# Opening q and k projections of the first mixer rewritten as one interleaved loop with pinned issue order for loads, splits and statistics

A Trainium2 kernel in Tile, reviewed for correctness before it was run.

## The reference

~~~python
import math
import jax, jax.numpy as jnp
from jax import lax
import numpy as np
D_MODEL = 2048
BATCH = 1
SEQ = 256
DEPTH = 2
CHUNK = 64
Q_BLOCK = 128
N_A_LAYERS = DEPTH // 2
N_B_LAYERS = DEPTH - N_A_LAYERS
HEAD_DIM = 128
A_HEADS = D_MODEL // (2 * HEAD_DIM)
A_QK_WIDTH = A_HEADS * 2 * HEAD_DIM
A_V_WIDTH = A_HEADS * 2 * HEAD_DIM
B_HEADS = D_MODEL // HEAD_DIM
B_WIDTH = B_HEADS * HEAD_DIM
ROT_DIM = HEAD_DIM // 4
ROPE_THETA = 500000.0
D_FF = 256 * ((8 * D_MODEL // 3 + 255) // 256)
CONV_WIDTH = 3
EPS = 1e-6
kernel_name = 'yoco_diffattn_stickbreaking_convffn'
def _rmsnorm(x, g):
    xf = x.astype(jnp.float32)
    y = xf * lax.rsqrt(jnp.mean(xf * xf, axis=-1, keepdims=True) + EPS)
    return (y * g.astype(jnp.float32)).astype(x.dtype)
def _rotary_tables(positions):
    inv_freq = ROPE_THETA ** (-jnp.arange(0, ROT_DIM, 2, dtype=jnp.float32) / ROT_DIM)
    ang = positions.astype(jnp.float32)[..., None] * inv_freq
    return jnp.cos(ang), jnp.sin(ang)
def _apply_partial_rotary(x, cos, sin):
    cos = cos[:, :, None, None, :]
    sin = sin[:, :, None, None, :]
    half = ROT_DIM // 2
    xr = x[..., :ROT_DIM].astype(jnp.float32)
    x1, x2 = xr[..., :half], xr[..., half:]
    rot = jnp.concatenate([x1 * cos - x2 * sin, x2 * cos + x1 * sin], axis=-1).astype(x.dtype)
    return jnp.concatenate([rot, x[..., ROT_DIM:]], axis=-1)
def _diff_attention(xn, w_qkv, q_g, k_g, lq1, lk1, lq2, lk2, subln_g, w_o, cos, sin, lambda_init):
    b, s, _ = xn.shape
    qkv = xn @ w_qkv
    q = qkv[..., :A_QK_WIDTH].reshape(b, s, A_HEADS, 2, HEAD_DIM)
    k = qkv[..., A_QK_WIDTH:2 * A_QK_WIDTH].reshape(b, s, A_HEADS, 2, HEAD_DIM)
    v = qkv[..., 2 * A_QK_WIDTH:].reshape(b, s, A_HEADS, 2 * HEAD_DIM)
    q = _apply_partial_rotary(_rmsnorm(q, q_g), cos, sin)
    k = _apply_partial_rotary(_rmsnorm(k, k_g), cos, sin)
    f32 = jnp.float32
    lam = (jnp.exp(jnp.sum(lq1.astype(f32) * lk1.astype(f32)))
           - jnp.exp(jnp.sum(lq2.astype(f32) * lk2.astype(f32))) + lambda_init)
    scale = HEAD_DIM ** -0.5
    outs = []
    for i0 in range(0, s, Q_BLOCK):
        kend = i0 + Q_BLOCK
        sc = jnp.einsum('bqhcd,bkhcd->bhcqk', q[:, i0:kend], k[:, :kend],
                        preferred_element_type=f32) * scale
        q_chunk = (i0 + jnp.arange(Q_BLOCK)) // CHUNK
        k_chunk = jnp.arange(kend) // CHUNK
        mask = k_chunk[None, :] <= q_chunk[:, None]
        p = jax.nn.softmax(jnp.where(mask, sc, -jnp.inf), axis=-1)
        w = p[:, :, 0] - lam * p[:, :, 1]
        outs.append(jnp.einsum('bhqk,bkhe->bqhe', w.astype(v.dtype), v[:, :kend]))
    o = jnp.concatenate(outs, axis=1)
    o = _rmsnorm(o, subln_g) * (1.0 - lambda_init)
    return o.reshape(b, s, A_V_WIDTH) @ w_o
def _stick_breaking(xn, w_q, k, v, w_o):
    b, s, _ = xn.shape
    q = (xn @ w_q).reshape(b, s, B_HEADS, HEAD_DIM)
    scale = HEAD_DIM ** -0.5
    outs = []
    for i0 in range(0, s, Q_BLOCK):
        kend = i0 + Q_BLOCK
        z = jnp.einsum('bqhd,bkhd->bhqk', q[:, i0:kend], k[:, :kend],
                       preferred_element_type=jnp.float32) * scale
        q_pos = i0 + jnp.arange(Q_BLOCK)
        k_pos = jnp.arange(kend)
        mask = k_pos[None, :] < q_pos[:, None]
        log_keep = jnp.where(mask, -jax.nn.softplus(z), 0.0)
        between = lax.cumsum(log_keep, axis=3, reverse=True) - log_keep
        log_a = jax.nn.log_sigmoid(z) + between
        a = jnp.where(mask, jnp.exp(log_a), 0.0)
        outs.append(jnp.einsum('bhqk,bkhd->bqhd', a.astype(v.dtype), v[:, :kend]))
    o = jnp.concatenate(outs, axis=1)
    return o.reshape(b, s, B_WIDTH) @ w_o
def _conv_ffn(xn, w_up, conv_w, conv_b, w_down):
    up = xn @ w_up
    u, g = up[..., :D_FF], up[..., D_FF:]
    g = lax.conv_general_dilated(g, conv_w[:, None, :], window_strides=(1,),
                                 padding=[(CONV_WIDTH - 1, 0)],
                                 dimension_numbers=('NWC', 'WIO', 'NWC'),
                                 feature_group_count=D_FF) + conv_b
    return (jax.nn.silu(g) * u) @ w_down
def setup_inputs(seed: int = 0) -> dict:
    key = jax.random.key(seed)
    ks = jax.random.split(key, 24)
    f32 = jnp.float32
    def nrm(k, shape, scale):
        return jax.random.normal(k, shape, f32) * scale
    def gain(k, shape):
        return 1.0 + 0.02 * jax.random.normal(k, shape, f32)
    x = jax.random.normal(ks[0], (BATCH, SEQ, D_MODEL), f32)
    offsets = jax.random.randint(ks[1], (BATCH, 1), 0, 64) * CHUNK
    positions = (offsets + jnp.arange(SEQ, dtype=jnp.int32)[None, :]).astype(jnp.int32)
    return {
        'x': x,
        'positions': positions,
        'attn_norm_g': gain(ks[2], (DEPTH, D_MODEL)),
        'ffn_norm_g': gain(ks[3], (DEPTH, D_MODEL)),
        'a_w_qkv': nrm(ks[4], (N_A_LAYERS, D_MODEL, 2 * A_QK_WIDTH + A_V_WIDTH), D_MODEL ** -0.5),
        'a_q_norm_g': gain(ks[5], (N_A_LAYERS, HEAD_DIM)),
        'a_k_norm_g': gain(ks[6], (N_A_LAYERS, HEAD_DIM)),
        'a_lambda_q1': nrm(ks[7], (N_A_LAYERS, HEAD_DIM), 0.1),
        'a_lambda_k1': nrm(ks[8], (N_A_LAYERS, HEAD_DIM), 0.1),
        'a_lambda_q2': nrm(ks[9], (N_A_LAYERS, HEAD_DIM), 0.1),
        'a_lambda_k2': nrm(ks[10], (N_A_LAYERS, HEAD_DIM), 0.1),
        'a_subln_g': gain(ks[11], (N_A_LAYERS, 2 * HEAD_DIM)),
        'a_w_o': nrm(ks[12], (N_A_LAYERS, A_V_WIDTH, D_MODEL), A_V_WIDTH ** -0.5),
        'kv_norm_g': gain(ks[13], (D_MODEL,)),
        'b_w_kv': nrm(ks[14], (D_MODEL, 2 * B_WIDTH), D_MODEL ** -0.5),
        'b_w_q': nrm(ks[15], (N_B_LAYERS, D_MODEL, B_WIDTH), D_MODEL ** -0.5),
        'b_w_o': nrm(ks[16], (N_B_LAYERS, B_WIDTH, D_MODEL), B_WIDTH ** -0.5),
        'ffn_w_up': nrm(ks[17], (DEPTH, D_MODEL, 2 * D_FF), D_MODEL ** -0.5),
        'ffn_conv_w': nrm(ks[18], (DEPTH, CONV_WIDTH, D_FF), CONV_WIDTH ** -0.5),
        'ffn_conv_b': nrm(ks[19], (DEPTH, D_FF), 0.01),
        'ffn_w_down': nrm(ks[20], (DEPTH, D_FF, D_MODEL), D_FF ** -0.5),
    }
def reference(x, positions, attn_norm_g, ffn_norm_g, a_w_qkv, a_q_norm_g, a_k_norm_g,
              a_lambda_q1, a_lambda_k1, a_lambda_q2, a_lambda_k2, a_subln_g, a_w_o,
              kv_norm_g, b_w_kv, b_w_q, b_w_o, ffn_w_up, ffn_conv_w, ffn_conv_b, ffn_w_down):
    cos, sin = _rotary_tables(positions)
    b, s, _ = x.shape
    h = x
    k_shared = None
    v_shared = None
    for layer in range(DEPTH):
        if layer < N_A_LAYERS:
            lambda_init = 0.8 - 0.6 * math.exp(-0.3 * layer)
            xn = _rmsnorm(h, attn_norm_g[layer])
            h = h + _diff_attention(xn, a_w_qkv[layer], a_q_norm_g[layer], a_k_norm_g[layer],
                                    a_lambda_q1[layer], a_lambda_k1[layer],
                                    a_lambda_q2[layer], a_lambda_k2[layer],
                                    a_subln_g[layer], a_w_o[layer], cos, sin, lambda_init)
        else:
            if layer == N_A_LAYERS:
                kv = _rmsnorm(h, kv_norm_g) @ b_w_kv
                k_shared = kv[..., :B_WIDTH].reshape(b, s, B_HEADS, HEAD_DIM)
                v_shared = kv[..., B_WIDTH:].reshape(b, s, B_HEADS, HEAD_DIM)
            j = layer - N_A_LAYERS
            xn = _rmsnorm(h, attn_norm_g[layer])
            h = h + _stick_breaking(xn, b_w_q[j], k_shared, v_shared, b_w_o[j])
        h = h + _conv_ffn(_rmsnorm(h, ffn_norm_g[layer]), ffn_w_up[layer], ffn_conv_w[layer],
                          ffn_conv_b[layer], ffn_w_down[layer])
    return h
_drawn_inputs = setup_inputs
def setup_inputs(seed=0):
    import zlib
    import numpy as np
    out = dict(_drawn_inputs(seed))
    spreads = {}
    factors = {'ffn_norm_g': 3.372,
     'a_q_norm_g': 3.36,
     'a_k_norm_g': 3.701,
     'a_subln_g': 3.715,
     'kv_norm_g': 16.48,
     'ffn_conv_b': 8.0}
    for name, (base, spread) in spreads.items():
        noise = np.random.default_rng([zlib.crc32(name.encode()), seed]).standard_normal(out[name].shape)
        drawn = base * np.exp(spread * noise) if base else spread * noise
        out[name] = __import__('jax').numpy.asarray(drawn.astype(out[name].dtype))
    for name, factor in factors.items():
        out[name] = (out[name] * factor).astype(out[name].dtype)
    return out
~~~

## The kernel before

This version passed the check below.

~~~python
import math
from contextlib import ExitStack, contextmanager
import numpy as np
import concourse.bass as bass
import concourse.tile as tile
from concourse import mybir
from concourse.masks import make_identity
from concourse._compat import with_exitstack
F32 = mybir.dt.float32
F32R = mybir.dt.float32r
I32 = mybir.dt.int32
AF = mybir.ActivationFunctionType
ALU = mybir.AluOpType
AX = mybir.AxisListType
P = 128
S = 256
NT = S // P
D = 2048
KT = D // P
DFF = 5632
CB = 512
NB = D // CB
KC = 2
KD = 4
HD = 128
EPS = 1e-6
SCALE = HD ** -0.5
LAMBDA_INIT = 0.8 - 0.6 * math.exp(0.0)
INV_FREQ = (np.float64(500000.0) ** (-np.arange(0, 32, 2) / 32)).astype(np.float32)
NEG = -1e30
HT_SHIFT = 128
def _two_pi_parts():
    rest, parts = 2.0 * math.pi, []
    for _ in range(3):
        m, e = math.frexp(rest)
        part = math.ldexp(math.floor(math.ldexp(m, 12)), e - 12)
        parts.append(part)
        rest -= part
    return parts + [float(np.float32(rest))]
@with_exitstack
def kernel_body(
    ctx: ExitStack,
    tc: tile.TileContext,
    x, x_t, positions, columns, vectors, a_w_qkv, a_w_o, b_w_kv, b_w_q, b_w_o,
    ffn_w_up0, ffn_w_up1, ffn_w_down0, ffn_w_down1, out,
):
    nc = tc.nc
    PSUM = bass.MemoryType.PSUM
    vec, act, pool, pe = nc.vector, nc.scalar, nc.gpsimd, nc.tensor
    const = ctx.enter_context(tc.tile_pool(name="const", bufs=1))
    wraw = ctx.enter_context(tc.tile_pool(name="wraw", bufs=3))
    wsplit = ctx.enter_context(tc.tile_pool(name="wsplit", bufs=4))
    xpool = ctx.enter_context(tc.tile_pool(name="xpool", bufs=2))
    small = ctx.enter_context(tc.tile_pool(name="small", bufs=2))
    ps_acc = ctx.enter_context(tc.tile_pool(name="ps_acc", bufs=2, space=PSUM))
    ps_misc = ctx.enter_context(tc.tile_pool(name="ps_misc", bufs=2, space=PSUM))
    turn = {"acc": [ps_acc], "misc": [ps_misc], "acc_n": 0, "misc_n": 0}
    @contextmanager
    def banks(name, use):
        with tc.tile_pool(name=f"ps_{name}", bufs=1 if use == "acc" else 2, space=PSUM) as extra:
            old = turn[use]
            turn[use] = old * 2 + [extra] * (1 if use == "acc" else 2)
            yield
            turn[use] = old
    def bank_tile(use, shape, name):
        pools = turn[use]
        turn[use + "_n"] += 1
        return pools[turn[use + "_n"] % len(pools)].tile(shape, F32, tag=use, name=name)
    NF = DFF // P
    cols = const.tile([P, 5 * KT + 8 * NF + 2], F32, name="cols")
    act.dma_start(cols[:, :5 * KT], columns[:, :5 * KT])
    G_A, G_F0, G_KV, G_Q, G_F1 = (cols[:, i * KT:(i + 1) * KT] for i in range(5))
    ccols = [cols[:, 5 * KT + 4 * NF * l:5 * KT + 4 * NF * (l + 1)] for l in range(2)]
    h = const.tile([P, NT, D], F32, name="h")
    ident = const.tile([P, P], F32, name="ident")
    make_identity(nc, ident)
    ones = const.tile([P, P], F32, name="ones")
    pool.memset(ones, 1.0)
    nones_f = const.tile([P, P], F32, name="nones_f")
    pool.memset(nones_f, -1.0)
    ntri_f = const.tile([P, P], F32, name="ntri_f")
    pool.affine_select(out=ntri_f, in_=nones_f, pattern=[[-1, P]], compare_op=ALU.is_ge, fill=0.0,
                       base=0, channel_multiplier=1)
    nones = const.tile([P, P], F32R, name="nones")
    vec.tensor_copy(nones, nones_f)
    ntri = const.tile([P, P], F32R, name="ntri")
    vec.tensor_copy(ntri, ntri_f)
    mhalf = const.tile([P, 8], F32, name="mhalf")
    pool.memset(mhalf, -0.5)
    halfpi = const.tile([P, 1], F32, name="halfpi")
    pool.memset(halfpi, math.pi / 2)
    wake = const.tile([P, 1], F32, name="wake")
    act.activation(wake, halfpi, AF.Square)
    def misc(shape, name):
        t = bank_tile("misc", [P, CB], name)
        n = int(np.prod(shape))
        v = t[:, :n]
        if len(shape) == 2:
            v = v.rearrange("p (a b) -> p a b", a=shape[0])
        return v
    last, los = {}, {}
    def stream(name, src, nk, gain=None, pieces=lambda k0: (KD,), before=None):
        for k0 in range(0, nk, KD):
            raw = wraw.tile([P, KD, CB], F32, tag="raw", name=f"raw_{name}_{k0}")
            i = 0
            for n in pieces(k0):
                if before:
                    before(k0 + i, n)
                part = slice(i, i + n)
                last["dma"] = nc.sync.dma_start(raw[:, part, :], src[k0 // KD, :, part, :])
                i += n
            for i in range(0, KD, KC):
                nm = f"{name}_{k0 + i}"
                hi = wsplit.tile([P, KC, CB], F32R, tag="whi", name=f"whi_{nm}")
                lo = wsplit.tile([P, KC, CB], F32R, tag="wlo", name=f"wlo_{nm}")
                if gain is None and len(pieces(k0)) == KD:
                    for j in range(KC):
                        act.copy(hi[:, j, :], raw[:, i + j, :])
                        vec.tensor_tensor(lo[:, j, :], raw[:, i + j, :], hi[:, j, :].bitcast(F32), ALU.subtract)
                elif gain is None:
                    act.copy(hi, raw[:, i:i + KC, :])
                    los[f"{name}_{k0 + i}"] = vec.tensor_tensor(lo, raw[:, i:i + KC, :], hi.bitcast(F32),
                                                                ALU.subtract)
                else:
                    for j in range(KC):
                        k = k0 + i + j
                        g = gain[:, k:k + 1]
                        act.activation(hi[:, j, :], raw[:, i + j, :], AF.Copy, scale=g)
                        vec.scalar_tensor_tensor(lo[:, j, :], raw[:, i + j, :], g, hi[:, j, :].bitcast(F32),
                                                 ALU.mult, ALU.subtract)
                yield k0 + i, hi, lo
    def gemm_tok(name, xt, nk, src, gain=None, pieces=lambda k0: (KD,), before=None, tok_first=False):
        acc = bank_tile("acc", [P, NT, CB], f"acc_{name}")
        def products(k, t, hi, lo):
            xh = xt[:, k, t * P:(t + 1) * P]
            xl = xt[:, k, S + t * P:S + (t + 1) * P]
            pe.matmul(acc[:, t, :], xh, hi, start=k == 0, stop=False)
            pe.matmul(acc[:, t, :], xh, lo, start=False, stop=False)
            pe.matmul(acc[:, t, :], xl, hi, start=False, stop=k == nk - 1)
        steps = ((k0 + j, hi[:, j, :], lo[:, j, :])
                 for k0, hi, lo in stream(name, src, nk, gain, pieces, before) for j in range(KC))
        if tok_first:
            steps = list(steps)
            for t in range(NT):
                for k, hi, lo in steps:
                    products(k, t, hi, lo)
        else:
            for k, hi, lo in steps:
                for t in range(NT):
                    products(k, t, hi, lo)
        return acc
    def gemm_feat(name, xt, src, pairs, gain=None):
        accs = [bank_tile("acc", [P, 2, CB], f"acc_{name}_{i}") for i in range(len(pairs))]
        for k0, hi, lo in stream(name, src, KT, gain):
            for acc, pair in zip(accs, pairs):
                for m, c in enumerate(pair):
                    for j in range(KC):
                        k = k0 + j
                        pe.matmul(acc[:, m, :], hi[:, j, c * P:(c + 1) * P], xt[:, k, :],
                                  start=k == 0, stop=k == KT - 1, skip_group_check=True)
                        pe.matmul(acc[:, m, :S], lo[:, j, c * P:(c + 1) * P], xt[:, k, :S],
                                  start=False, stop=k == KT - 1, skip_group_check=True)
        return accs
    ss_of = {}
    def stats_block(name, b):
        if name not in ss_of:
            ss_of[name] = small.tile([P, NT, NB], F32, tag="ss", name=f"ss_{name}")
        for t in range(NT):
            junk = small.tile([P, CB], F32, tag="junk", name=f"junk_{name}{b}{t}")
            act.activation(junk, h[:, t, b * CB:(b + 1) * CB], AF.Square,
                           accum_out=ss_of[name][:, t, b:b + 1])
    def xT_block(xt, name, b, gain):
        for i in range(CB // P // 2):
            pt = misc([2, S], f"pt_{name}_{b}_{i}")
            for m in range(2):
                k = b * (CB // P) + 2 * i + m
                for t in range(NT):
                    pe.transpose(pt[:, m, t * P:(t + 1) * P], h[:, t, k * P:(k + 1) * P], ident)
            k = b * (CB // P) + 2 * i
            if gain is None:
                act.copy(xt[:, k:k + 2, :S], pt)
                vec.tensor_tensor(xt[:, k:k + 2, S:], pt, xt[:, k:k + 2, :S].bitcast(F32), ALU.subtract)
            else:
                for m in range(2):
                    g = gain[:, k + m:k + m + 1]
                    act.activation(xt[:, k + m, :S], pt[:, m, :], AF.Copy, scale=g)
                    vec.scalar_tensor_tensor(xt[:, k + m, S:], pt[:, m, :], g,
                                             xt[:, k + m, :S].bitcast(F32), ALU.mult, ALU.subtract)
    def inv_rms(name, ss, n, width):
        ms = small.tile([P, n], F32, tag="ms", name=f"ms_{name}")
        vec.tensor_scalar(ms, ss, 1.0 / width, EPS, ALU.mult, ALU.add)
        r = small.tile([P, n], F32, tag="rinv", name=f"rinv_{name}", bufs=4)
        pool.tensor_tensor(r, ms, mhalf[:, :n], ALU.pow)
        return r
    def token_factor(name):
        tot = small.tile([P, NT], F32, tag="tot", name=f"tot_{name}")
        vec.tensor_reduce(tot, ss_of[name], AX.X, ALU.add)
        ms = small.tile([P, NT], F32, tag="ms", name=f"ms_{name}")
        vec.tensor_scalar(ms, tot, 1.0 / D, EPS, ALU.mult, ALU.add)
        rs = small.tile([P, NT], F32, tag="rs", name=f"rs_{name}")
        pool.tensor_tensor(rs, ms, mhalf[:, :NT], ALU.pow)
        return rs
    def norm_factor(name):
        rs = token_factor(name)
        pt = misc([S], f"pt_rs_{name}")
        for t in range(NT):
            diag = small.tile([P, P], F32, tag="diag", name=f"diag_{name}{t}")
            vec.tensor_scalar(diag, ident, rs[:, t:t + 1], None, ALU.mult)
            pe.matmul(pt[:, t * P:(t + 1) * P], ones, diag, start=t == 0, stop=t == NT - 1,
                      skip_group_check=True)
        rb = small.tile([P, S], F32, tag="rsb", name=f"rsb_{name}")
        act.copy(rb, pt)
        return rs, rb
    PAD = P
    def shifted(pool, tag, name, k, shift):
        t = pool.tile([P, k * 2 * S + PAD], F32R, tag=tag, name=name)
        o = shift // 4
        return t[:, o:o + k * 2 * S].rearrange("p (k s) -> p k s", k=k)
    def new_xt(name):
        return xpool.tile([P, KT, 2 * S], F32R, tag="xt", name=name)
    def ffn(l, xt, rb, then):
        up, dn = ((ffn_w_up0, ffn_w_down0), (ffn_w_up1, ffn_w_down1))[l]
        cc = ccols[l]
        groups, f = [], 0
        for n in (4, 4, 4, 4, 4, 2):
            groups.append((f, n))
            f += n
        assert f * 256 == DFF
        with tc.tile_pool(name=f"ffn{l}", bufs=2) as fp:
            def up_group(gi):
                b0, n = groups[gi]
                hT = shifted(fp, "hT", f"hT{l}_{gi}", 8, HT_SHIFT)
                for b in range(b0, b0 + n):
                    accs = gemm_feat(f"up{l}_{b}", xt, up[b], [(0, 2), (1, 3)])
                    for i, acc in enumerate(accs):
                        ft = 2 * b + i
                        r = 2 * (b - b0) + i
                        nm = f"{l}_{ft}"
                        side = fp.tile([P, 2, S], F32, tag="side", name=f"side{nm}")
                        act.copy(side, acc[:, :, S:])
                        ug = fp.tile([P, 2, S], F32, tag="ug", name=f"ug{nm}")
                        vec.tensor_tensor(ug, acc[:, :, :S], side, ALU.add)
                        un = fp.tile([P, 2, S], F32, tag="un", name=f"un{nm}")
                        pool.tensor_tensor(un, ug, rb.unsqueeze(1).broadcast_to([P, 2, S]), ALU.mult)
                        gn = un[:, 1, :]
                        cv = fp.tile([P, S], F32, tag="cv", name=f"cv{nm}")
                        w = lambda j: cc[:, j * NF + ft:j * NF + ft + 1]
                        act.activation(cv, gn, AF.Identity, scale=w(2), bias=w(3))
                        vec.scalar_tensor_tensor(cv[:, 1:], gn[:, :S - 1], w(1), cv[:, 1:], ALU.mult, ALU.add)
                        vec.scalar_tensor_tensor(cv[:, 2:], gn[:, :S - 2], w(0), cv[:, 2:], ALU.mult, ALU.add)
                        sg = fp.tile([P, S], F32, tag="sg", name=f"sg{nm}")
                        act.activation(sg, cv, AF.Silu)
                        hh = fp.tile([P, S], F32, tag="hh", name=f"hh{nm}")
                        vec.tensor_tensor(hh, sg, un[:, 0, :], ALU.mult)
                        act.copy(hT[:, r, :S], hh)
                        vec.tensor_tensor(hT[:, r, S:], hh, hT[:, r, :S].bitcast(F32), ALU.subtract)
                return hT
            def down_group(gi, hT):
                b0, n = groups[gi]
                for c in range(NB):
                    end = l == 1 and gi == len(groups) - 1 and c == NB - 1
                    acc = gemm_tok(f"dn{l}_{gi}_{c}", hT, 2 * n, dn[c, b0 // 2:(b0 + n) // 2], tok_first=end)
                    for t in range(NT) if end else (slice(0, NT),):
                        hs = h[:, t, c * CB:(c + 1) * CB]
                        vec.tensor_tensor(hs, acc[:, t, :], hs, ALU.add)
                        if gi == len(groups) - 1:
                            then(c, t)
            prev = up_group(0)
            for gi in range(1, len(groups)):
                cur = up_group(gi)
                down_group(gi - 1, prev)
                prev = cur
            down_group(len(groups) - 1, prev)
    def project_out(name, xt, w, then):
        for c in range(NB):
            acc = gemm_tok(f"{name}_{c}", xt, KT, w[c])
            hs = h[:, :, c * CB:(c + 1) * CB]
            vec.tensor_tensor(hs, acc, hs, ALU.add)
            then(c)
    mixer_a = ExitStack()
    mixer_a.enter_context(banks("a", "misc"))
    warm = misc([P], "warm")
    for i in range(9):
        pe.matmul(warm, nones_f, nones_f, start=i == 0, stop=i == 8)
    xa = new_xt("xa")
    x_raw = xpool.tile([P, KT, S], F32, tag="xt", name="x_raw")
    def load_x(k0, n):
        src = x_raw[:, k0:k0 + n, :]
        (act if k0 == 0 else nc.sync).dma_start(src, x_t[:, k0:k0 + n, :])
        for j in range(n):
            k = k0 + j
            g = G_A[:, k:k + 1]
            act.activation(xa[:, k, :S], src[:, j, :], AF.Copy, scale=g)
            vec.scalar_tensor_tensor(xa[:, k, S:], src[:, j, :], g, xa[:, k, :S].bitcast(F32),
                                     ALU.mult, ALU.subtract)
    def first_pieces(k0):
        return (1, 1, 1, 1) if k0 == 0 else (2, 2) if k0 == KD else (KD,)
    acc_q0 = gemm_tok("q0", xa, KT, a_w_qkv[0], pieces=first_pieces, before=load_x)
    x_v = x.rearrange("(t p) d -> p t d", p=P)
    def load_h(k0, n):
        if k0 == 0:
            return
        c = slice((k0 - n) * P, k0 * P)
        with tc.issue_after(last["dma"].ins):
            nc.sync.dma_start(h[:, :, c], x_v[:, :, c])
    acc_k0 = gemm_tok("k0", xa, KT, a_w_qkv[NB], before=load_h)
    load_h(KT, KD)
    with tc.issue_after(last["dma"].ins):
        nc.sync.dma_start(cols[:, 5 * KT:], columns[:, 5 * KT:])
    k0_lo = los[f"k0_{KD}"]
    for b in range(NB):
        stats_block("xa", b)
    rs_a = token_factor("xa")
    oa = new_xt("oa")
    with tc.tile_pool(name="mixa", bufs=2) as ap, tc.tile_pool(name="mixa1", bufs=1) as ap1:
        with tc.issue_after(k0_lo.ins):
            pos_i = ap1.tile([P, NT], I32, name="pos_i")
            pool.dma_start(pos_i, positions)
            pos = ap1.tile([P, NT], F32, name="pos")
            vec.tensor_copy(pos, pos_i)
            freq = ap1.tile([P, 16], F32, name="freq")
            for i, f in enumerate(INV_FREQ):
                pool.memset(freq[:, i:i + 1], float(f))
            ang = ap1.tile([P, NT, 16], F32, name="ang")
            for t in range(NT):
                vec.tensor_scalar(ang[:, t, :], freq, pos[:, t:t + 1], None, ALU.mult)
            parts = _two_pi_parts()
            for rnd in range(2):
                q = ap1.tile([P, NT, 16], F32, name=f"turns{rnd}")
                vec.tensor_scalar(q, ang, 1.0 / (2.0 * math.pi), None, ALU.mult)
                qi = ap1.tile([P, NT, 16], I32, name=f"turns_i{rnd}")
                vec.tensor_copy(qi, q)
                n = ap1.tile([P, NT, 16], F32, name=f"turns_n{rnd}")
                vec.tensor_copy(n, qi)
                nh = ap1.tile([P, NT, 16], F32R, name=f"turns_h{rnd}")
                vec.tensor_copy(nh, n)
                nl = ap1.tile([P, NT, 16], F32, name=f"turns_l{rnd}")
                vec.tensor_tensor(nl, n, nh.bitcast(F32), ALU.subtract)
                for part in parts:
                    for m in (nh.bitcast(F32), nl):
                        nxt = ap1.tile([P, NT, 16], F32, name="ang_next", tag="ang_next", bufs=2)
                        vec.scalar_tensor_tensor(nxt, m, -part, ang, ALU.mult, ALU.add)
                        ang = nxt
            over = ap1.tile([P, NT, 16], F32, name="over")
            under = ap1.tile([P, NT, 16], F32, name="under")
            vec.tensor_scalar(over, ang, math.pi, -2.0 * math.pi, ALU.is_gt, ALU.mult)
            vec.tensor_scalar(under, ang, -math.pi, 2.0 * math.pi, ALU.is_lt, ALU.mult)
            red = ap1.tile([P, NT, 16], F32, name="red")
            vec.tensor_tensor(red, ang, over, ALU.add)
            vec.tensor_tensor(red, red, under, ALU.add)
            vec.tensor_scalar(red, red, 3.1415925, -3.1415925, ALU.min, ALU.max)
            mag = ap1.tile([P, NT, 16], F32, name="mag")
            act.activation(mag, red, AF.Abs)
            cos2 = ap1.tile([P, NT, 2, 16], F32, name="cos2")
            sin2 = ap1.tile([P, NT, 2, 16], F32, name="sin2")
            for i in range(2):
                act.activation(cos2[:, :, i, :], mag, AF.Sin, scale=-1.0, bias=halfpi)
            act.activation(sin2[:, :, 1, :], red, AF.Sin)
            vec.tensor_scalar(sin2[:, :, 0, :], sin2[:, :, 1, :], -1.0, None, ALU.mult)
            vecs = ap1.tile([P, 6, HD], F32, name="vecs")
            pool.dma_start(vecs, vectors.rearrange("v d -> (v d)").partition_broadcast(P))
            gq, gk = vecs[:, 4, :], vecs[:, 5, :]
            lp = ap1.tile([P, 2, HD], F32, name="lam_p")
            vec.tensor_tensor(lp, vecs[:, 0:2, :], vecs[:, 2:4, :], ALU.mult)
            ex = ap1.tile([P, 2], F32, name="lam_e")
            vec.tensor_reduce(ex, lp, AX.X, ALU.add)
            act.activation(ex, ex, AF.Exp)
            lam = ap1.tile([P, 1], F32, name="lam")
            vec.tensor_tensor(lam, ex[:, 0:1], ex[:, 1:2], ALU.subtract)
            vec.tensor_scalar(lam, lam, LAMBDA_INIT, None, ALU.add)
            subg = ap1.tile([P, 2], F32, name="subg")
            vec.tensor_scalar(subg, cols[:, 5 * KT + 8 * NF:], 1.0 - LAMBDA_INIT, None, ALU.mult)
        def normed_T(name, acc, gain):
            rot = []
            for t in range(NT):
                nm = f"{name}{t}"
                qs = ap.tile([P, 4, HD], F32, tag="qs", name=f"qs_{nm}")
                act.activation(qs.rearrange("p a b -> p (a b)"), acc[:, t, :], AF.Copy, scale=rs_a[:, t:t + 1])
                sq = ap.tile([P, 4, HD], F32, tag="sq", name=f"sq_{nm}")
                pool.tensor_tensor(sq, qs, qs, ALU.mult)
                ss = ap.tile([P, 4], F32, tag="qss", name=f"qss_{nm}")
                vec.tensor_reduce(ss, sq, AX.X, ALU.add)
                r = inv_rms(nm, ss, 4, HD)
                qn = ap.tile([P, 4, HD], F32, tag="qn", name=f"qn_{nm}")
                for i in range(4):
                    vec.scalar_tensor_tensor(qn[:, i, :], qs[:, i, :], r[:, i:i + 1], gain, ALU.mult, ALU.mult)
                c = cos2[:, t, :, :].rearrange("p a b -> p (a b)").unsqueeze(1).broadcast_to([P, 4, 32])
                sn = sin2[:, t, :, :]
                t1 = ap.tile([P, 4, 32], F32, tag="t1", name=f"t1_{nm}")
                t2 = ap.tile([P, 4, 32], F32, tag="t2", name=f"t2_{nm}")
                vec.tensor_tensor(t1, qn[:, :, 0:32], c, ALU.mult)
                vec.tensor_tensor(t2[:, :, 0:16], qn[:, :, 16:32],
                                  sn[:, 0, :].unsqueeze(1).broadcast_to([P, 4, 16]), ALU.mult)
                vec.tensor_tensor(t2[:, :, 16:32], qn[:, :, 0:16],
                                  sn[:, 1, :].unsqueeze(1).broadcast_to([P, 4, 16]), ALU.mult)
                vec.tensor_tensor(qn[:, :, 0:32], t1, t2, ALU.add)
                rot.append(qn)
            qT = ap.tile([P, 4, S], F32, tag=f"{name[0]}T", name=f"{name}T")
            for i in range(2):
                pt = misc([2, S], f"pt_{name}{i}")
                for m in range(2):
                    for t in range(NT):
                        pe.transpose(pt[:, m, t * P:(t + 1) * P], rot[t][:, 2 * i + m, :], ident)
                if i == 0:
                    act.copy(qT[:, 0:2, :], pt)
                else:
                    vec.tensor_copy(qT[:, 2:4, :], pt)
            return qT
        def diff_weights(name, qT, kT, hd):
            wT = ap.tile([P, 3 * P], F32, tag="wT", name=f"wT_{name}", bufs=4)
            ptw = misc([3 * P], f"ptw_{name}")
            for t in range(NT):
                nk = (t + 1) * P
                nm = f"{name}_{t}"
                sc = misc([2, S], f"sc_{nm}")
                for c in range(2):
                    pe.matmul(sc[:, c, :nk], qT[:, 2 * hd + c, t * P:(t + 1) * P], kT[:, 2 * hd + c, :nk],
                              start=c == 0, stop=c == 1, skip_group_check=True)
                vec.memset(sc[0:64, :, nk - 64:nk], NEG)
                mx = ap.tile([P, 2], F32, tag="mx", name=f"mx_{nm}")
                vec.tensor_reduce(mx, sc[:, :, :nk], AX.X, ALU.max)
                nmx = ap.tile([P, 2], F32, tag="nmx", name=f"nmx_{nm}")
                vec.tensor_scalar(nmx, mx, -SCALE, None, ALU.mult)
                pr = ap.tile([P, 2, S], F32, tag="pr", name=f"pr_{nm}")
                sm = ap.tile([P, 2], F32, tag="sm", name=f"sm_{nm}")
                for c in range(2):
                    act.activation(pr[:, c, :nk], sc[:, c, :nk], AF.Exp, scale=SCALE, bias=nmx[:, c:c + 1],
                                   accum_out=sm[:, c:c + 1])
                rc = ap.tile([P, 2], F32, tag="rc", name=f"rc_{nm}")
                vec.reciprocal(rc, sm)
                c1 = ap.tile([P, 1], F32, tag="c1", name=f"c1_{nm}")
                vec.tensor_tensor(c1, rc[:, 1:2], lam, ALU.mult)
                pw = ap.tile([P, S], F32, tag="pw", name=f"pw_{nm}")
                vec.tensor_scalar(pw[:, :nk], pr[:, 1, :nk], c1, None, ALU.mult)
                vec.scalar_tensor_tensor(pw[:, :nk], pr[:, 0, :nk], rc[:, 0:1], pw[:, :nk], ALU.mult, ALU.subtract)
                pe.transpose(ptw[:, t * P:(t + 1) * P], pw[:, 0:P], ident)
                if t == 1:
                    pe.transpose(ptw[:, 2 * P:3 * P], pw[:, P:2 * P], ident)
            vec.tensor_copy(wT, ptw)
            return wT
        def diff_out(name, wT, v, hd, k0):
            po = misc([NT, S], f"po_{name}")
            vs = v[:, :, hd * S:(hd + 1) * S]
            pe.matmul(po[:, 0, :], wT[:, 0:P], vs[:, 0, :], start=True, stop=True, skip_group_check=True)
            pe.matmul(po[:, 1, :], wT[:, P:2 * P], vs[:, 0, :], start=False, stop=False, skip_group_check=True)
            pe.matmul(po[:, 1, :], wT[:, 2 * P:3 * P], vs[:, 1, :], start=False, stop=True, skip_group_check=True)
            ss = ap.tile([P, NT], F32, tag="oss", name=f"oss_{name}")
            for t in range(NT):
                junk = small.tile([P, CB], F32, tag="junk", name=f"junko_{name}{t}")
                act.activation(junk[:, :S], po[:, t, :], AF.Square, accum_out=ss[:, t:t + 1])
            r = inv_rms(f"o{name}", ss, NT, S)
            on = ap.tile([P, NT, S], F32, tag="on", name=f"on_{name}")
            for t in range(NT):
                vec.tensor_scalar(on[:, t, :], po[:, t, :], r[:, t:t + 1], None, ALU.mult)
            pt = misc([2, S], f"pto_{name}")
            for e in range(2):
                for t in range(NT):
                    pe.transpose(pt[:, e, t * P:(t + 1) * P], on[:, t, e * P:(e + 1) * P], ident)
            for e in range(2):
                act.activation(oa[:, k0 + e, :S], pt[:, e, :], AF.Copy, scale=subg[:, e:e + 1])
                vec.scalar_tensor_tensor(oa[:, k0 + e, S:], pt[:, e, :], subg[:, e:e + 1],
                                         oa[:, k0 + e, :S].bitcast(F32), ALU.mult, ALU.subtract)
        def pair_weights(i, accq=None, acck=None):
            accq = accq or gemm_tok(f"q{i}", xa, KT, a_w_qkv[i])
            qT = normed_T(f"q{i}", accq, gq)
            kT = normed_T(f"k{i}", acck or gemm_tok(f"k{i}", xa, KT, a_w_qkv[NB + i]), gk)
            return [diff_weights(f"a{i}{hd}", qT, kT, hd) for hd in range(2)]
        def pair_out(i, wTs):
            accv = gemm_tok(f"v{i}", xa, KT, a_w_qkv[2 * NB + i])
            v = ap.tile([P, NT, CB], F32, tag="v", name=f"v{i}", bufs=1)
            for t in range(NT):
                act.activation(v[:, t, :], accv[:, t, :], AF.Copy, scale=rs_a[:, t:t + 1])
            for hd in range(2):
                diff_out(f"a{i}{hd}", wTs[hd], v, hd, 4 * i + 2 * hd)
        pair_out(0, pair_weights(0, acc_q0, acc_k0))
        pair_out(1, pair_weights(1))
        w2, w3 = pair_weights(2), pair_weights(3)
        pair_out(2, w2)
        pair_out(3, w3)
    xf = new_xt("xf0")
    def into(xt, name, gain):
        def then(c, t=None):
            xT_block(xt, name, c, gain)
            stats_block(name, c)
        return then
    project_out("ao", oa, a_w_o, into(xf, "xf0", G_F0))
    mixer_a.close()
    with banks("f0", "acc"):
        _, rb = norm_factor("xf0")
        xb = new_xt("xb")
        ffn(0, xf, rb, into(xb, "xb", None))
    rs_b, rb = norm_factor("xb")
    rbq = small.tile([P, S], F32, tag="rbq", name="rbq", bufs=1)
    vec.tensor_scalar(rbq, rb, SCALE, None, ALU.mult)
    ob = new_xt("ob")
    with tc.tile_pool(name="mixb", bufs=2) as bp, \
            tc.tile_pool(name="mixb_z", bufs=1, space=PSUM) as zpool:
        def heads_T(name, w, gain, r):
            accs = gemm_feat(name, xb, w, [(0, 1), (2, 3)], gain=gain)
            oT = bp.tile([P, 4, S], F32, tag=name[0], name=f"{name}T")
            for i, acc in enumerate(accs):
                side = bp.tile([P, 2, S], F32, tag="side", name=f"side{name}{i}")
                act.copy(side, acc[:, :, S:])
                ug = bp.tile([P, 2, S], F32, tag="ug", name=f"ug{name}{i}")
                vec.tensor_tensor(ug, acc[:, :, :S], side, ALU.add)
                pool.tensor_tensor(oT[:, 2 * i:2 * i + 2, :], ug,
                                   r.unsqueeze(1).broadcast_to([P, 2, S]), ALU.mult)
            return oT
        W2 = 2 * S
        def causal(t):
            for v in (t[:, 0:W2].rearrange("p (a b) -> p a b", a=2)[:, :, 0:P],
                      t[:, W2:].rearrange("p (a b) -> p a b", a=2)):
                pool.affine_select(out=v, in_=v, pattern=[[0, 2], [1, P]], compare_op=ALU.is_gt, fill=0.0,
                                   base=0, channel_multiplier=-1)
        def stick(name, kT, qT, hd):
            bank = zpool.tile([P, 2, CB], F32, tag="z", name=f"z_{name}")
            z = bank.rearrange("p a b -> p (a b)")[:, :W2 + S]
            for m in range(2):
                pe.matmul(z[:, m * S:(m + 1) * S], kT[:, hd + m, 0:P], qT[:, hd + m, :], start=m == 0, stop=False,
                          skip_group_check=True)
                pe.matmul(z[:, W2 + m * P:W2 + (m + 1) * P], kT[:, hd + m, P:S], qT[:, hd + m, P:S], start=m == 0,
                          stop=False, skip_group_check=True)
            e = bp.tile([P, W2 + S], F32, tag="e", name=f"e_{name}", bufs=1)
            act.activation(e, z, AF.Abs)
            act.activation(e, e, AF.Exp, scale=-1.0)
            act.activation(e, e, AF.Ln, bias=1.0)
            sp = bp.tile([P, W2 + S], F32, tag="sp", name=f"sp_{name}", bufs=1)
            vec.scalar_tensor_tensor(sp, z, 0.0, e, ALU.max, ALU.add)
            causal(sp)
            sh = bp.tile([P, W2 + S], F32R, tag="sh", name=f"sh_{name}", bufs=1)
            act.copy(sh, sp)
            sl = bp.tile([P, W2 + S], F32R, tag="sl", name=f"sl_{name}", bufs=1)
            vec.tensor_tensor(sl, sp, sh.bitcast(F32), ALU.subtract)
            late = z[:, 0:W2].rearrange("p (a b) -> p a b", a=2)[:, :, P:S]
            for part in (sh, sl):
                pe.matmul(z[:, 0:W2], ntri, part[:, 0:W2], start=False, stop=False, skip_group_check=True)
                pe.matmul(late, nones, part[:, W2:].rearrange("p (a b) -> p a b", a=2), start=False, stop=part is sl,
                          skip_group_check=True)
                pe.matmul(z[:, W2:], ntri, part[:, W2:], start=False, stop=part is sl, skip_group_check=True)
            a = bp.tile([P, W2 + S], F32, tag="a", name=f"a_{name}", bufs=4)
            act.activation(a, z, AF.Exp)
            causal(a)
            return a
        for qd in range(NB):
            kT = heads_T(f"k{qd}", b_w_kv[qd], G_KV, rb)
            qT = heads_T(f"q{qd}", b_w_q[qd], G_Q, rbq)
            As = [stick(f"b{qd}{hd}", kT, qT, hd) for hd in (0, 2)]
            accv = gemm_tok(f"bv{qd}", xb, KT, b_w_kv[NB + qd], gain=G_KV)
            v = bp.tile([P, NT, CB], F32, tag="v", name=f"bv{qd}")
            for t in range(NT):
                act.activation(v[:, t, :], accv[:, t, :], AF.Copy, scale=rs_b[:, t:t + 1])
            for hd in range(4):
                po = misc([S], f"pob_{qd}{hd}")
                a = As[hd // 2]
                m = hd % 2
                pe.matmul(po, v[:, 0, hd * P:(hd + 1) * P], a[:, m * S:(m + 1) * S], start=True, stop=False,
                          skip_group_check=True)
                pe.matmul(po[:, P:S], v[:, 1, hd * P:(hd + 1) * P], a[:, W2 + m * P:W2 + (m + 1) * P], start=False, stop=True,
                          skip_group_check=True)
                k = 4 * qd + hd
                act.copy(ob[:, k, :S], po)
                vec.tensor_tensor(ob[:, k, S:], po, ob[:, k, :S].bitcast(F32), ALU.subtract)
    xf = new_xt("xf1")
    project_out("bo", ob, b_w_o, into(xf, "xf1", G_F1))
    with banks("f1", "acc"):
        _, rb = norm_factor("xf1")
        out_v = out.rearrange("(t p) d -> p t d", p=P)
        def store(c, t):
            nc.sync.dma_start(out_v[:, t, c * CB:(c + 1) * CB], h[:, t, c * CB:(c + 1) * CB])
        ffn(1, xf, rb, store)
_OUTS = [((S, D), 'float32')]
def _blocks(w):
    k, n = w.shape
    return w.reshape(k // (KD * P), KD, P, n // CB, CB).transpose(3, 0, 2, 1, 4)
def _up_blocks(w):
    v = w.reshape(KT // KD, KD, P, 2, DFF // 256, 256).transpose(4, 0, 2, 1, 3, 5)
    return v.reshape(DFF // 256, KT // KD, P, KD, CB)
def _layout(a):
    rows = [a['attn_norm_g'][0], a['ffn_norm_g'][0], a['kv_norm_g'], a['attn_norm_g'][1], a['ffn_norm_g'][1]]
    for l in range(2):
        rows += [a['ffn_conv_w'][l], a['ffn_conv_b'][l]]
    rows.append(a['a_subln_g'][0])
    columns = np.concatenate([r.reshape(-1, P) for r in rows], axis=0).T
    vectors = np.concatenate([a['a_lambda_q1'], a['a_lambda_q2'], a['a_lambda_k1'], a['a_lambda_k2'],
                              a['a_q_norm_g'], a['a_k_norm_g']], axis=0)
    return {
        'x': a['x'][0],
        'x_t': a['x'][0].reshape(S, KT, P).transpose(2, 1, 0),
        'positions': a['positions'][0].reshape(NT, P).T,
        'columns': columns,
        'vectors': vectors,
        'a_w_qkv': _blocks(a['a_w_qkv'][0]),
        'a_w_o': _blocks(a['a_w_o'][0]),
        'b_w_kv': _blocks(a['b_w_kv']),
        'b_w_q': _blocks(a['b_w_q'][0]),
        'b_w_o': _blocks(a['b_w_o'][0]),
        'ffn_w_up0': _up_blocks(a['ffn_w_up'][0]),
        'ffn_w_up1': _up_blocks(a['ffn_w_up'][1]),
        'ffn_w_down0': _blocks(a['ffn_w_down'][0]),
        'ffn_w_down1': _blocks(a['ffn_w_down'][1]),
    }
def kernel(**inputs):
    import concourse.bacc as _bacc
    from concourse.bass_utils import run_bass_kernel_spmd as _run
    nc = _bacc.Bacc("TRN2", target_bir_lowering=False, num_devices=1)
    arrays, args = {}, []
    for name, a in _layout({k: np.asarray(v) for k, v in inputs.items()}).items():
        a = np.ascontiguousarray(a)
        arrays[f"in_{name}_dram"] = a
        args.append(nc.dram_tensor(f"in_{name}_dram", a.shape, mybir.dt.from_np(a.dtype),
                                   kind="ExternalInput").ap())
    for i, (shape, dtype) in enumerate(_OUTS):
        dt = mybir.dt.from_np(np.dtype(dtype))
        args.append(nc.dram_tensor(f"out_{i}_dram", shape, dt, kind="ExternalOutput").ap())
    with tile.TileContext(nc, schedule_with_timeline_sim=True) as tc:
        kernel_body(tc, *args)
    r = _run(nc, [arrays], core_ids=[0])
    return r.results[0]["out_0_dram"].reshape(1, S, D)
~~~

## The change

The first q and k projections share the activation `xa`, so the new code runs them together. Each trip over four contraction tiles loads x, the q weights and the k weights, splits all three into high and low parts, and feeds two accumulators. Loads, splits and the statistics of `h` are passed through `tc.keep_in_program_order`, so that the queues follow the written order and the tensor engine starts early on small first pieces. The generic `stream` and `gemm_tok` lose their special hooks, and the warm-up grows from 9 to 11 matmuls.

~~~diff
--- before.py
+++ after.py
@@ -97,58 +97,46 @@
         v = t[:, :n]
         if len(shape) == 2:
             v = v.rearrange("p (a b) -> p a b", a=shape[0])
         return v
-    last, los = {}, {}
-    def stream(name, src, nk, gain=None, pieces=lambda k0: (KD,), before=None):
+    def stream(name, src, nk, gain=None):
         for k0 in range(0, nk, KD):
             raw = wraw.tile([P, KD, CB], F32, tag="raw", name=f"raw_{name}_{k0}")
-            i = 0
-            for n in pieces(k0):
-                if before:
-                    before(k0 + i, n)
-                part = slice(i, i + n)
-                last["dma"] = nc.sync.dma_start(raw[:, part, :], src[k0 // KD, :, part, :])
-                i += n
+            nc.sync.dma_start(raw, src[k0 // KD])
             for i in range(0, KD, KC):
                 nm = f"{name}_{k0 + i}"
                 hi = wsplit.tile([P, KC, CB], F32R, tag="whi", name=f"whi_{nm}")
                 lo = wsplit.tile([P, KC, CB], F32R, tag="wlo", name=f"wlo_{nm}")
-                if gain is None and len(pieces(k0)) == KD:
-                    for j in range(KC):
-                        act.copy(hi[:, j, :], raw[:, i + j, :])
-                        vec.tensor_tensor(lo[:, j, :], raw[:, i + j, :], hi[:, j, :].bitcast(F32), ALU.subtract)
-                elif gain is None:
+                if gain is None:
                     act.copy(hi, raw[:, i:i + KC, :])
-                    los[f"{name}_{k0 + i}"] = vec.tensor_tensor(lo, raw[:, i:i + KC, :], hi.bitcast(F32),
-                                                                ALU.subtract)
+                    vec.tensor_tensor(lo, raw[:, i:i + KC, :], hi.bitcast(F32), ALU.subtract)
                 else:
                     for j in range(KC):
                         k = k0 + i + j
                         g = gain[:, k:k + 1]
                         act.activation(hi[:, j, :], raw[:, i + j, :], AF.Copy, scale=g)
                         vec.scalar_tensor_tensor(lo[:, j, :], raw[:, i + j, :], g, hi[:, j, :].bitcast(F32),
                                                  ALU.mult, ALU.subtract)
                 yield k0 + i, hi, lo
-    def gemm_tok(name, xt, nk, src, gain=None, pieces=lambda k0: (KD,), before=None, tok_first=False):
+    def tok_products(acc, xt, k, nk, t, hi, lo):
+        xh = xt[:, k, t * P:(t + 1) * P]
+        xl = xt[:, k, S + t * P:S + (t + 1) * P]
+        pe.matmul(acc[:, t, :], xh, hi, start=k == 0, stop=False)
+        pe.matmul(acc[:, t, :], xh, lo, start=False, stop=False)
+        pe.matmul(acc[:, t, :], xl, hi, start=False, stop=k == nk - 1)
+    def gemm_tok(name, xt, nk, src, gain=None, tok_first=False):
         acc = bank_tile("acc", [P, NT, CB], f"acc_{name}")
-        def products(k, t, hi, lo):
-            xh = xt[:, k, t * P:(t + 1) * P]
-            xl = xt[:, k, S + t * P:S + (t + 1) * P]
-            pe.matmul(acc[:, t, :], xh, hi, start=k == 0, stop=False)
-            pe.matmul(acc[:, t, :], xh, lo, start=False, stop=False)
-            pe.matmul(acc[:, t, :], xl, hi, start=False, stop=k == nk - 1)
         steps = ((k0 + j, hi[:, j, :], lo[:, j, :])
-                 for k0, hi, lo in stream(name, src, nk, gain, pieces, before) for j in range(KC))
+                 for k0, hi, lo in stream(name, src, nk, gain) for j in range(KC))
         if tok_first:
             steps = list(steps)
             for t in range(NT):
                 for k, hi, lo in steps:
-                    products(k, t, hi, lo)
+                    tok_products(acc, xt, k, nk, t, hi, lo)
         else:
             for k, hi, lo in steps:
                 for t in range(NT):
-                    products(k, t, hi, lo)
+                    tok_products(acc, xt, k, nk, t, hi, lo)
         return acc
     def gemm_feat(name, xt, src, pairs, gain=None):
         accs = [bank_tile("acc", [P, 2, CB], f"acc_{name}_{i}") for i in range(len(pairs))]
         for k0, hi, lo in stream(name, src, KT, gain):
@@ -161,15 +149,15 @@
                         pe.matmul(acc[:, m, :S], lo[:, j, c * P:(c + 1) * P], xt[:, k, :S],
                                   start=False, stop=k == KT - 1, skip_group_check=True)
         return accs
     ss_of = {}
-    def stats_block(name, b):
+    def stats_block(name, b, place=lambda ins: ins):
         if name not in ss_of:
             ss_of[name] = small.tile([P, NT, NB], F32, tag="ss", name=f"ss_{name}")
         for t in range(NT):
             junk = small.tile([P, CB], F32, tag="junk", name=f"junk_{name}{b}{t}")
-            act.activation(junk, h[:, t, b * CB:(b + 1) * CB], AF.Square,
-                           accum_out=ss_of[name][:, t, b:b + 1])
+            place(act.activation(junk, h[:, t, b * CB:(b + 1) * CB], AF.Square,
+                                 accum_out=ss_of[name][:, t, b:b + 1]))
     def xT_block(xt, name, b, gain):
         for i in range(CB // P // 2):
             pt = misc([2, S], f"pt_{name}_{b}_{i}")
             for m in range(2):
@@ -279,38 +267,66 @@
             then(c)
     mixer_a = ExitStack()
     mixer_a.enter_context(banks("a", "misc"))
     warm = misc([P], "warm")
-    for i in range(9):
-        pe.matmul(warm, nones_f, nones_f, start=i == 0, stop=i == 8)
+    for i in range(11):
+        pe.matmul(warm, nones_f, nones_f, start=i == 0, stop=i == 10)
     xa = new_xt("xa")
     x_raw = xpool.tile([P, KT, S], F32, tag="xt", name="x_raw")
-    def load_x(k0, n):
-        src = x_raw[:, k0:k0 + n, :]
-        (act if k0 == 0 else nc.sync).dma_start(src, x_t[:, k0:k0 + n, :])
-        for j in range(n):
-            k = k0 + j
-            g = G_A[:, k:k + 1]
-            act.activation(xa[:, k, :S], src[:, j, :], AF.Copy, scale=g)
-            vec.scalar_tensor_tensor(xa[:, k, S:], src[:, j, :], g, xa[:, k, :S].bitcast(F32),
-                                     ALU.mult, ALU.subtract)
-    def first_pieces(k0):
-        return (1, 1, 1, 1) if k0 == 0 else (2, 2) if k0 == KD else (KD,)
-    acc_q0 = gemm_tok("q0", xa, KT, a_w_qkv[0], pieces=first_pieces, before=load_x)
     x_v = x.rearrange("(t p) d -> p t d", p=P)
-    def load_h(k0, n):
-        if k0 == 0:
-            return
-        c = slice((k0 - n) * P, k0 * P)
-        with tc.issue_after(last["dma"].ins):
-            nc.sync.dma_start(h[:, :, c], x_v[:, :, c])
-    acc_k0 = gemm_tok("k0", xa, KT, a_w_qkv[NB], before=load_h)
-    load_h(KT, KD)
-    with tc.issue_after(last["dma"].ins):
-        nc.sync.dma_start(cols[:, 5 * KT:], columns[:, 5 * KT:])
-    k0_lo = los[f"k0_{KD}"]
-    for b in range(NB):
-        stats_block("xa", b)
+    accs = {w: bank_tile("acc", [P, NT, CB], f"acc_{w}0") for w in "qk"}
+    los = []
+    in_order = tc.keep_in_program_order
+    def first_parts(k, n, todo):
+        for j in range(n) if todo[0][0] == "q" else ():
+            g = G_A[:, k + j:k + j + 1]
+            xh, xl = xa[:, k + j, :S], xa[:, k + j, S:]
+            in_order(act.activation(xh, x_raw[:, k + j, :], AF.Copy, scale=g))
+            in_order(vec.scalar_tensor_tensor(xl, x_raw[:, k + j, :], g, xh.bitcast(F32), ALU.mult, ALU.subtract))
+        for _, raw, hi, lo in todo:
+            in_order(act.copy(hi, raw))
+            los.append(in_order(vec.tensor_tensor(lo, raw, hi.bitcast(F32), ALU.subtract)))
+    def load_h(b):
+        c = slice(b * CB, (b + 1) * CB)
+        in_order(nc.sync.dma_start(h[:, :, c], x_v[:, :, c]))
+    for k0 in range(0, KT, KD):
+        raw = {w: wraw.tile([P, KD, CB], F32, tag="raw", name=f"raw_{w}0_{k0}") for w in "qk"}
+        src = {"q": a_w_qkv[0], "k": a_w_qkv[NB]}
+        cuts = (1, 1, 2) if k0 == 0 else (KD,)
+        i = 0
+        for n in cuts:
+            part = slice(i, i + n)
+            in_order((act if k0 == 0 else nc.sync).dma_start(x_raw[:, k0 + i:k0 + i + n, :],
+                                                             x_t[:, k0 + i:k0 + i + n, :]))
+            for w in "qk":
+                in_order(nc.sync.dma_start(raw[w][:, part, :], src[w][k0 // KD, :, part, :]))
+            i += n
+        blocks = {KD: (0, 1), 2 * KD: (2, 3)}
+        for b in blocks.get(k0, ()):
+            load_h(b)
+        order = [(w, i) for i in range(0, KD, KC) for w in "qk"]
+        if k0 == KT - KD:
+            order = [(w, i) for w in "qk" for i in range(0, KD, KC)]
+        parts = {}
+        for w, i in order:
+            parts[w, i] = tuple(wsplit.tile([P, KC, CB], F32R, tag=f"w{p}", name=f"w{p}_{w}0_{k0 + i}")
+                                for p in ("hi", "lo"))
+            if k0 == 0 and w == "k":
+                for j in range(KC):
+                    first_parts(i + j, 1, [(v, raw[v][:, i + j, :], parts[v, i][0][:, j, :], parts[v, i][1][:, j, :])
+                                           for v in "qk"])
+            elif k0 > 0:
+                first_parts(k0 + i, KC, [(w, raw[w][:, i:i + KC, :], *parts[w, i])])
+                if i == KD - KC and (k0, w) in ((2 * KD, "k"), (KT - KD, "q")):
+                    for b in blocks[KD if w == "k" else 2 * KD]:
+                        stats_block("xa", b, in_order)
+        for w, i in order:
+            for j in range(KC):
+                for t in range(NT):
+                    tok_products(accs[w], xa, k0 + i + j, KT, t, parts[w, i][0][:, j, :], parts[w, i][1][:, j, :])
+    acc_q0, acc_k0 = accs["q"], accs["k"]
+    nc.sync.dma_start(cols[:, 5 * KT:], columns[:, 5 * KT:])
+    k0_lo = los[-4]
     rs_a = token_factor("xa")
     oa = new_xt("oa")
     with tc.tile_pool(name="mixa", bufs=2) as ap, tc.tile_pool(name="mixa1", bufs=1) as ap1:
         with tc.issue_after(k0_lo.ins):
~~~

## The check

The check is the build for the chip, then a run in the instruction-level simulator with its race detector on. The run must end, and the outputs must be finite and agree with the reference within bounds. The ways it can end:

A. it passes
B. a data race: two accesses to the same memory (SBUF, PSUM or DRAM) that nothing orders, a PSUM bank conflict among them
C. a semaphore race: a wait that different increments can meet, or an increment or clear that is not ordered with a wait and can change what the wait sees
D. deadlock or hang: instructions wait on each other for ever, whether the build finds the cycle, the simulator stops, or the run times out
E. NaN or inf turns up in an output or on the way
F. wrong values: finite, but they differ from the reference by more than the check allows
G. a read of memory that was never written or still holds another tile's data, or an access out of bounds
H. the build refuses the kernel: no space, an operand or instruction that the hardware rules do not allow, or a check of the builder such as low-precision accumulation
I. the chip stops the program with an error

## The review, before the run

**Raw weight slots.** `wraw` has 3 slots and the loop writes eight tiles, alternating q and k.
- Trip 0 takes two slots. In trip 1, q takes the third and k needs `raw_q0_0` freed.
- The readers of `raw_q0_0` are the copies and subtractions of trip 0, all written before trip 1's loads.
- Every later tile n needs tile n-3, whose readers lie in an earlier trip. No slot wait points forward.

**Split slots.** `wsplit` has 4 slots per tag, and a trip creates exactly four `whi` and four `wlo` tiles before its matmuls.
- This is the tightest count. A fifth tile before the matmuls would deadlock, but there is none.
- The next trip's first tile needs the q tile at `i = 0`, whose matmuls were written in the previous trip.
- In trip 0 nothing is emitted at `w == "q"`. At `w == "k"` both tiles exist, and the list over `"qk"` writes q first. First-write order therefore equals creation order.

**Pinned order against data.** The pinned instructions on sync, scalar and vector are in written order, and every data and slot dependency also points backwards in that order.
- The statistics for blocks 0 and 1 sit in trip 2 after the last k split. Their `load_h` is in trip 1.
- Blocks 2 and 3 are loaded in trip 2 and squared in trip 3 after the q splits.
- The pinned chain cannot close a cycle, whether it works per engine or globally.

**Coverage of `xa` and `x_raw`.** `for j in range(n) if todo[0][0] == "q" else ()` writes `xa` once per k.
- Trip 0 covers 0 to 3 through `first_parts(i + j, 1, ...)`. Later trips cover k0+i and k0+i+1 in the q call.
- `cuts` sums to 4 in trip 0 and is `(KD,)` afterwards. Weights and x use the same `part`, so all rows are written before being read.
- `x_raw` and `xa` fill the two `xt` slots as before. `oa` takes over a slot after `x_raw` has no more readers.

**PSUM.** Each accumulator is two banks, so q and k fill `ps_acc` (4 banks); misc and the extra pool add 2 + 2, for 8 in total.
- Each token block has its own bank, with `start=k == 0` only on its first product.
- The Trainium skill's "PSUM — Partial Sum Buffer" page says a starting matmul clears the bits of its whole bank. No two open groups share a bank here.
- k ascends for both accumulators, including trip 3, where all q precedes all k. `stop` falls on k = 15.
- `acc_v0` needs `acc_q0` freed, and its reader `normed_T` is written earlier.

**Statistics.** All four column blocks of `ss_xa` are written before `token_factor("xa")` reads them. The `place` default leaves other callers unchanged.

**Anchor.** `los` holds 8 + 12 = 20 entries, so `los[-4]` is the q low part at k = 12, a vector instruction. `issue_after` puts the rotary vector work behind it, and nothing earlier needs that work. The anchor affects time only.

**Tail of `cols`.** Its load lost `issue_after`. It writes columns from `5 * KT` on, disjoint from `G_A`. Its readers (`ccols`, `subg`) depend on the data and are ordered by access tracking.

**Removed hooks.** No remaining caller uses `pieces`, `before` or `last`. `nc.sync.dma_start(raw, src[k0 // KD])` has the shape `[P, KD, CB]` on both sides. The per-row split form is gone from `stream`, and trip 0 spells it out.

**Numerics.** The same three products per k are accumulated in the same order, so values match the earlier version. The warm-up starts at 0 and stops at 10, and its result is never read.

**Least trusted.** `in_order = tc.keep_in_program_order` is new here. It must accept both DMA and compute instructions and return its argument, because `k0_lo.ins` comes from the returned value. If not, the build stops. The code's use of the return value in `los.append` speaks for it.

Chances: A 88%, B 2%, C 1%, D 4%, E 0.5%, F 1%, G 1%, H 2%, I 0.5%.

Forecast: A

## The result

The version passed the check. It also gave the right result on a Trainium2 chip.

## Which parts matter

Each of these was run through the same check:

- the change without its part at lines 101 to 111 (from `last, los = {}, {}`) of the kernel before: passed the check

## Why

The version passed, and the printed code gives an order for each risky place.

**Split tiles.** `wsplit` has 4 slots per tag, and `order` names four `(w, i)` pairs per trip. All four splits are therefore written before the loop that calls `tok_products`. The next trip's first split waits for matmuls written in the previous trip, and those need nothing written in the later trip. In trip 0 nothing is emitted at `w == "q"`; at `w == "k"` the inner list over `"qk"` writes q first.

**Raw weights.** Eight tiles in the order q, k, q, k pass through `bufs=3`. Tile n waits for tile n-3: the k tile of trip 1 waits for the q tile of trip 0, and the k tile of trip 3 for the q tile of trip 2. Those readers always lie in an earlier trip. This matters because `in_order` pins both the loads and the splits, so a load that waited for a later split could close a cycle.

**Statistics in the pinned scalar stream.** Blocks 0 and 1 are loaded in trip 1 (`blocks = {KD: (0, 1), ...}`) and squared in trip 2. Blocks 2 and 3 are loaded in trip 2 and squared in trip 3. Each square follows its load in program order. Squaring a block in a trip before its load would have put the reader ahead of its writer.

**One activation split per k.** `todo[0][0] == "q"` limits the `xa` writes to the q call, or in trip 0 to the joint call whose first entry is q. The k splits in the same trip then have no `xa` work of their own. If the first entry had been k in every call, `xa` would never have been written before the matmuls read it.

**Row coverage.** `cuts` sums to 4 in every trip, and the x load (`k0 + i:k0 + i + n`) and both weight loads (`part`) step through the same `i` and `n`. A sum of 3 would leave a row unwritten.

**PSUM.** Each accumulator tile has two banks and each token block has its own. `start=k == 0` falls on the first product of a block. k rises for both accumulators, also in trip 3, where the changed `order` puts all of q before k. An order that reached k = 0 late would clear the bank's bits in mid-sum. With two `ps_acc` slots, two `ps_misc` slots and two extra misc banks, the total is 4 + 2 + 2 = 8.

**Anchor.** `los` gets 4 × 2 entries in trip 0 and 4 in each later trip, 20 in all. `los[-4]` is the q low part at k = 12, a vector instruction written before the rotary block, so the added edge points backwards.

**Tail of `cols`.** Its load writes from column `5 * KT`, disjoint from the gain columns, and its readers depend on it through the tile.

**What the runs decide.** The run that left out the change at lines 101 to 111 also passed. There `stream` keeps the old hooks with their defaults, which issue one transfer of four rows, as the new line does. So that part is not needed for correctness. No run of the new code leaves out the pinned loop, the statistics placement or the new anchor alone, so the argument for those rests on reading. Whether the pins are needed for correctness, and whether they save time, is not run.

## On a chip

A simulator pass by itself leaves open whether the result holds on a chip; the Trainium skill's "DMA: Bandwidth & Descriptors" page says that DMAs on one queue need not complete in order, so a consumer cannot take its transfer as complete from queue order alone. This version is also reported to have given the right result on a Trainium2 chip, which closes that for the run reported; speed is not shown.

## The review in hindsight

The forecast was right. The step that decided it was counting both pools against the trips: "Every later tile n needs tile n-3, whose readers lie in an earlier trip", together with the check that every data and slot dependency points backwards in the pinned order.

The place named as least trusted, whether `keep_in_program_order` accepts DMA and compute instructions and returns its argument, could not be read from the code. The pass shows that it accepts both kinds here and that what it returns for a vector instruction has the `.ins` that `k0_lo.ins` reads.

One sentence claimed more than it showed: "A fifth tile before the matmuls would deadlock". The fifth first write would wait for the matmuls of the trip's first split tile. Those matmuls are written later but read only that first hi and lo pair and `xa`, and the tensor instructions are not passed to `in_order`. No cycle follows from the count alone; such a variant is not run. The forecast did not depend on this sentence. "Weights and x use the same `part`" was also inexact: the x load spells out its own bounds, `k0 + i:k0 + i + n`, which cover the matching rows.

## What to carry to other kernels

When instructions are pinned to program order, list the slot waits and data waits of each pinned instruction and check that every one points to something written earlier. Count tiles per trip against the slots, but call an excess a deadlock only after finding the cycle that closes. When two accumulations are interleaved, check that each keeps its own banks and that its starting matmul is the first of its sum issued there, or, where they share a bank on disjoint columns, that only the first matmul issued in that bank starts, because the Trainium skill's "PSUM — Partial Sum Buffer" page says a starting matmul clears the bits of the whole bank in the quadrants it writes.
